# Hybrid convolution and attention layer with routed and shared mixture-of-experts

A Trainium2 kernel in raw Bass, and a series of changes to it. Each change is traced through the code, then its result is given.

The kernel runs eight token tiles of 128 rows through projections, a short causal convolution, windowed attention, an output projection and a router, then runs shared and routed expert jobs. Each engine has its own program, and hand-placed semaphores order the programs; in the front part every engine walks the tiles with `step(T, N, NN, B)`, working on the current, next, next-but-one and previous tile at once. SP loads `x` and the projection and expert weights, shifts the convolution input through `u_dram` and stores the shared results to `out2`. Pool computes the inverse square roots, stores `xn_dram` and `x1_dram`, scatters routing slots into `table`, gathers token rows into the two halves of `xg` and adds routed results into `out2` and `x1_dram`. PE multiplies and transposes into PSUM, and ACT and DVE read PSUM and do the elementwise work.

## The inputs

The reference program's inputs, by name, type and shape:

~~~text
x: float32 [1, 1024, 1024]
mix_norm_w: float32 [1, 1024]
w_in: float32 [1, 1024, 2304]
conv_w: float32 [1, 3, 512]
q_norm_w: float32 [1, 64]
k_norm_w: float32 [1, 64]
sinks: float32 [1, 8]
conv_out_norm_w: float32 [1, 512]
attn_out_norm_w: float32 [1, 512]
w_out: float32 [1, 1024, 1024]
ffn_norm_w: float32 [1, 1024]
w_router: float32 [1, 1024, 64]
router_bias: float32 [1, 64]
w_exp_gate: float32 [1, 64, 1024, 256]
w_exp_up: float32 [1, 64, 1024, 256]
w_exp_down: float32 [1, 64, 256, 1024]
w_sh_gate: float32 [1, 1024, 256]
w_sh_up: float32 [1, 1024, 256]
w_sh_down: float32 [1, 256, 1024]
~~~

## The kernel

This version passes the check below. Parts that the changes do not touch are left out, as marked.

~~~python
from contextlib import ExitStack
import concourse.bass as bass
from concourse import mybir
F32 = mybir.dt.float32
BF16 = mybir.dt.bfloat16
I32 = mybir.dt.int32
ALU = mybir.AluOpType
ACT = mybir.ActivationFunctionType
AX = mybir.AxisListType
P = 128
EPS = 1e-6
BIG = 1e30
SCALE_ROUTED = 2.5
class Tile:
    def __init__(self, t):
        self.t, self.par, self.buf, self.use = t, t % 2, (t + 1) % 3, t // 3 + 1
        self.rows = slice(t * P, (t + 1) * P)
def hymba_moe(nc, x, mix_norm_w, w_in, conv_w, q_norm_w, k_norm_w, sinks, conv_out_norm_w, attn_out_norm_w,
              w_out, ffn_norm_w, w_router, router_bias, w_exp_gate, w_exp_up, w_exp_down, w_sh_gate, w_sh_up,
              w_sh_down, out):
    S, D = x.shape[1], x.shape[2]
    DC = conv_w.shape[2]
    HD = q_norm_w.shape[1]
    NH = sinks.shape[1]
    DA = NH * HD
    DIN = w_in.shape[2]
    DKV = (DIN - 3 * DC - DA) // 2
    NKV = DKV // HD
    HP = NH // NKV
    NE = w_router.shape[2]
    FE = w_exp_gate.shape[3]
    NG, TOPG, TOPK = 8, 4, 8
    EG = NE // NG
    NT = S // P
    KT = D // P
    FT = FE // P
    assert NT == 8 and KT == 8 and NKV == 2 and DC == DA == 512 and FT == 2
    HB = P // 2
    JMAX = S * TOPK // P + NE // 2
    JT = JMAX + 6
    MIN_JOBS = S * TOPK // P
    NSLOT = 4
    NSH = NT
    SLOTW = 3 * KT * FE
    x2, out2 = x[0], out[0]
    mixw_d, convw_d = mix_norm_w[0], conv_w[0]
    with ExitStack() as ctx:
        def sb(name, shape, dt=F32):
            return ctx.enter_context(nc.sbuf_tensor(name, shape, dt))
        def sem(name):
            return ctx.enter_context(nc.semaphore(name))
        u_dram = nc.dram_tensor("u_dram", [S + 2, DC], F32).ap()
        xn_dram = nc.dram_tensor("xn_dram", [S, D], F32).ap()
        x1_dram = nc.dram_tensor("x1_dram", [S, D], F32).ap()
        table = nc.dram_tensor("slot_table", [NE * S, 2], F32).ap()
        psP = ctx.enter_context(nc.psum_tensor("psP", [P, 2, 512], F32))
        psT = ctx.enter_context(nc.psum_tensor("psT", [P, 8, 128], F32))
        psW = ctx.enter_context(nc.psum_tensor("psW", [P, 4, 512], F32))
        WIN = KT * DIN
        wts = sb("wts", [P, WIN + KT * D])
        w_in_sb = wts[:, 0:WIN].rearrange("p (k n) -> p k n", k=KT)
        w_out_sb = wts[:, WIN:WIN + KT * D].rearrange("p (k n) -> p k n", k=KT)
        assert WIN == 3 * SLOTW and KT * D >= SLOTW
        ident = sb("ident", [P, P])
        minus_half = sb("minus_half", [P, 16])
        ones_bf = sb("ones_bf", [P, P], BF16)
        tri_bf = sb("tri_bf", [P, P], BF16)
        upper_bf = sb("upper_bf", [NE, 2 * NE], BF16)
        gtri = sb("gtri", [P, NG, NG])
        bias = sb("bias", [P, NH, 2 * P])
        iota_j = sb("iota_j", [NE, 2 * JT])
        mixw = sb("mixw", [P, KT])
        outw = sb("outw", [P, KT])
        qw = sb("qw", [P, 1])
        kw = sb("kw", [P, 1])
        sink = sb("sink", [P, NH])
        convw = sb("convw", [P, 3, DC])
        ffnw = sb("ffnw", [P, D])
        rbias = sb("rbias", [P, NE])
        wr = sb("wr", [P, KT, NE])
        zrow = sb("zrow", [2, DC])
        one_col = sb("one_col", [P, 1])
        AREA = 14 * 1024
        area = sb("area", [P, AREA])
        at = [0]
        def cut(words):
            at[0] += words
            assert at[0] <= AREA
            return area[:, at[0] - words:at[0]]
        x_sb = cut(3 * D).rearrange("p (b n) -> p b n", b=3)
# ... lines 91 to 94 left out
        yT = xnT = cut(D).rearrange("p (k n) -> p k n", k=KT)
        ys = cut(DC + DA)
        y_conv, y_attn = ys[:, 0:DC], ys[:, DC:DC + DA]
        c_sb, h_sb, b_sb, q_sb = cut(DC), cut(DC), cut(DC), cut(DA)
        u1, u2 = cut(DC), cut(DC)
        setup = pT.rearrange("p h k -> p (h k)")
        dist_i = setup[:, 0:2 * P].bitcast(I32)
# ... lines 102 to 106 left out
        kv_sb = sb("kv_sb", [P, 2, 2 * DKV])
        u_sb = c_sb
        kn = sb("kn", [P, DKV])
        qT = sb("qT", [P, HP, P])
# ... lines 111 to 153 left out
        GUW = KT * FE
# ... lines 155 to 180 left out
        s_wout_ld = sem("wout_ld")
        s_init_st = sem("init_st")
        s_u_st = sem("u_st")
        s_u_ld = sem("u_ld")
        s_xn_st = sem("xn_st")
        x1_st = [sem(f"x1_st{b}") for b in range(2)]
# ... lines 187 to 250 left out
        r_ld = [sem(f"r_ld{b}") for b in range(2)]
        sh_st = [sem(f"sh_st{b}") for b in range(2)]
        win_ld = [sem(f"win_ld_{g}") for g in ("c", "h", "b", "q", "kv")]
        gu_ld = [sem(f"gu_ld{b}") for b in range(NSLOT)]
# ... lines 255 to 257 left out
        N_CONST = 11
        GROUPS = [("c", DC, DC), ("h", 2 * DC, DC), ("b", 0, DC), ("q", 3 * DC, DA), ("kv", 3 * DC + DA, 2 * DKV)]
        NGR = len(GROUPS)
        N_RT = NG + 17
        N_SL = 5
        CD = 13
        J_TAB = 3
        tiles = [Tile(t) for t in range(NT)]
        def front(step):
            for T in tiles:
                N = tiles[T.t + 1] if T.t + 1 < NT else None
                NN = tiles[T.t + 2] if T.t + 2 < NT else None
                step(T, N, NN, tiles[T.t - 1] if T.t else None)
        def routed_jobs(eng, c, jobs):
            pairs = eng.value_load(n_jobs[0:1, 2 + c:3 + c], min_val=MIN_JOBS // 2 - c, max_val=JMAX // 2)
            full = eng.value_load(n_jobs[0:1, 4 + c:5 + c], min_val=MIN_JOBS // 4 - c, max_val=JMAX // 4)
            with eng.Fori(0, full) as i:
                jobs(i * 2, (0, 1))
                jobs(i * 2 + 1, (0, 1))
            two = eng.alloc_register(f"two_{c}")
            eng.reg_load(two, n_jobs[0:1, 6 + c:7 + c])
            with eng.If_ne(two, 0):
                jobs(full * 2, (0, 1))
            one = eng.alloc_register(f"one_{c}")
            eng.reg_load(one, n_jobs[0:1, 8 + c:9 + c])
            with eng.If_ne(one, 0):
                jobs(pairs, (0,))
            return one
        def carry(eng):
            eng.sem_inc(carried[eng.engine], 1)
        def bc(ap, shape):
            return ap.to_broadcast(shape)
        block = ctx.enter_context(nc.Block())
        @block.sync
        def _(sp):
            def load_x(T):
                sp.dma_start(x_sb[:, T.buf], x2[T.rows, :]).then_inc(x_ld[T.buf], 16)
            load_x(tiles[0])
            for g, (_, c0, n) in enumerate(GROUPS):
                sp.dma_start(w_in_sb[:, :, c0:c0 + n], w_in[0].rearrange("(k p) n -> p k n", p=P)[:, :, c0:c0 + n]) \
                  .then_inc(win_ld[g], 16)
                if g == 2:
                    sp.wait_ge(s_const_pool, 15)
            load_x(tiles[1])
            sp.dma_start(w_out_sb, w_out[0].rearrange("(k p) n -> p k n", p=P)).then_inc(s_wout_ld, 16)
            load_x(tiles[2])
            sp.wait_ge(s_const_dve, 5)
            sp.dma_start(table.rearrange("(p q j) c -> p q (j c)", p=P, q=NE * S // (P * P)),
                         bc(tabT[:, 0:P, :].rearrange("p j c -> p (j c)").unsqueeze(1), [P, NE * S // (P * P), 2 * P])) \
              .then_inc(s_init_st, 16)
            sp.dma_start(u_dram[0:2, :], zrow[:, :]).then_inc(s_init_st, 16)
            sp.wait_ge(s_init_st, 32)
            def shift_u(T):
                sp.wait_ge(s_u_ready, T.t + 1)
                sp.dma_start(u_dram[T.t * P + 2:(T.t + 1) * P + 2, :], u_sb).then_inc(s_u_st, 16)
                sp.wait_ge(s_u_st, (T.t + 1) * 16)
                if T.t:
                    sp.wait_ge(s_conv, T.t * 6)
                sp.dma_start(u1, u_dram[T.t * P + 1:(T.t + 1) * P + 1, :]).then_inc(s_u_ld, 16)
                sp.dma_start(u2, u_dram[T.t * P:(T.t + 1) * P, :]).then_inc(s_u_ld, 16)
            shift_u(tiles[0])
            def step(T, N, NN, B):
                if B and NN:
                    sp.wait_ge(x1_st[B.par], (B.t // 2 + 1) * 16)
                    sp.wait_ge(s_xn_ready, T.t * 3)
                    load_x(NN)
                if N:
                    shift_u(N)
            front(step)
            def load_gu(slot, gate, up):
                w = wts[:, slot * SLOTW:slot * SLOTW + 2 * GUW]
                sp.dma_start(w[:, 0:GUW], gate.rearrange("(p k) f -> p (k f)", k=KT)).then_inc(gu_ld[slot], 16)
                sp.dma_start(w[:, GUW:2 * GUW], up.rearrange("(p k) f -> p (k f)", k=KT)).then_inc(gu_ld[slot], 16)
            def load_dn(slot, down):
                w = wts[:, slot * SLOTW + 2 * GUW:(slot + 1) * SLOTW]
                sp.dma_start(w, down.rearrange("(p k) f -> p (k f)", k=FT)).then_inc(dn_ld[slot], 16)
            def load_w(slot, gate, up, down):
                load_gu(slot, gate, up)
                load_dn(slot, down)
            sp.wait_ge(s_proj, NT * NGR)
            load_w(0, w_sh_gate[0], w_sh_up[0], w_sh_down[0])
            load_w(1, w_exp_gate[0, 0], w_exp_up[0, 0], w_exp_down[0, 0])
            load_w(2, w_exp_gate[0, 1], w_exp_up[0, 1], w_exp_down[0, 1])
            def shared_rows(j, par):
                sp.dma_start(xg[:, par], xn_dram[bass.ds(j * P, P), :]).then_inc(r_ld[par], 16)
            sp.wait_ge(s_x1_ready, NT)
            sp.wait_ge(s_xn_st, 16 * (NT - 1))
            sp.wait_ge(x1_st[0], 8 * NT)
            shared_rows(0, 0)
            shared_rows(1, 1)
            sp.wait_ge(s_xn_st, 16 * NT)
            sp.wait_ge(x1_st[1], 8 * NT)
            sp.wait_ge(s_pv, NT)
            load_w(3, w_exp_gate[0, 2], w_exp_up[0, 2], w_exp_down[0, 2])
            def shared_out(j, par):
                sp.wait_ge(s_y_ready, j + 1)
                sp.dma_start(out2[bass.ds(j * P, P), :], ysb[:, par]).then_inc(sh_st[par], 16)
            for j in range(NSH):
                if j + 2 < NSH:
# ... lines 357 to 360 left out
            def expert(w, e):
                return w[0, bass.ds(e, 1)].rearrange("a k f -> (a k) f")
# ... lines 363 to 381 left out
        def _(pool):
            def const(dst, src):
                pool.dma_start(dst, src, allow_slow_non_contiguous=True).then_inc(s_const_ld, 16)
# ... lines 385 to 391 left out
            def rsqrt(out_, in_, n, sem_, before):
                pool.wait_ge(sem_, before)
                nc.gpsimd.tensor_tensor(out_, in_, minus_half[:, 0:n], ALU.pow).then_inc(sem_, 1)
            def rsqrt_x(T):
                rsqrt(st_x[:, 2:3], st_x[:, 1:2], 1, s_x_rms, T.t * 2 + 1)
# ... lines 397 to 403 left out
            const(convw[:, :, :].rearrange("p k n -> p (k n)"), conv_w[0].rearrange("k n -> (k n)").partition_broadcast(P))
            const(ffnw[:, :], ffn_norm_w[0].partition_broadcast(P))
            const(rbias[:, :], router_bias[0].partition_broadcast(P))
            const(wr[:, :, :].rearrange("p k n -> p (k n)"), w_router[0].rearrange("(p k) n -> p (k n)", k=KT))
            nc.gpsimd.memset(ones_bf[:, :], 1.0).then_inc(s_const_pool, 1)
            nc.gpsimd.memset(tri_bf[:, :], 1.0).then_inc(s_const_pool, 1)
            nc.gpsimd.memset(upper_bf[:, :], 1.0).then_inc(s_const_pool, 1)
            nc.gpsimd.memset(gtri[:, :, :], 1.0).then_inc(s_const_pool, 1)
            pool.wait_ge(s_const_pool, 7)
            nc.gpsimd.affine_select(out=tri_bf[:, :], in_=tri_bf[:, :], compare_op=ALU.is_gt, fill=0.0, base=0,
                                    pattern=[[1, P]], channel_multiplier=-1).then_inc(s_const_pool, 1)
            nc.gpsimd.affine_select(out=upper_bf[:, 0:NE], in_=upper_bf[:, 0:NE], compare_op=ALU.is_gt, fill=0.0,
                                    base=0, pattern=[[1, NE]], channel_multiplier=-1).then_inc(s_const_pool, 1)
            nc.gpsimd.affine_select(out=upper_bf[:, NE:2 * NE], in_=upper_bf[:, NE:2 * NE], compare_op=ALU.is_ge,
                                    fill=0.0, base=0, pattern=[[1, NE]], channel_multiplier=-1) \
                .then_inc(s_const_pool, 1)
            nc.gpsimd.affine_select(out=gtri[:, :, :], in_=gtri[:, :, :], compare_op=ALU.is_gt, fill=0.0, base=0,
                                    pattern=[[1, NG], [-1, NG]], channel_multiplier=0).then_inc(s_const_pool, 1)
            nc.gpsimd.iota(dist_i, pattern=[[-P, 2], [-1, P]], base=P, channel_multiplier=1) \
                .then_inc(s_const_pool, 1)
            nc.gpsimd.iota(iota_ji, pattern=[[1, 2], [2, JT]], base=0, channel_multiplier=0).then_inc(s_const_pool, 1)
            nc.gpsimd.iota(eo_i, pattern=[[S, NE]], base=0, channel_multiplier=0).then_inc(s_const_pool, 1)
            nc.gpsimd.iota(tok_i[:, :, :], pattern=[[P, NT], [0, 8]], base=0, channel_multiplier=1) \
                .then_inc(s_const_pool, 1)
            def store(T):
                pool.wait_ge(s_xn_ready, (T.t + 1) * 3)
                pool.dma_start(xn_dram[T.rows, :], xn).then_inc(s_xn_st, 16)
                pool.dma_start(x1_dram[T.rows, :], x_sb[:, T.buf]).then_inc(x1_st[T.par], 16)
            def rsqrt_qk(T):
                rsqrt(st_q[:, 2, :], st_q[:, 1, :], NH + NKV, s_qk_norm, T.t * 8 + 5)
            def rsqrt_yc(T):
                rsqrt(st_y[:, 2, 0:1], st_y[:, 1, 0:1], 1, s_yc_rms, T.t * 2 + 1)
            def rsqrt_ya(T):
                rsqrt(st_y[:, 2, 1:2], st_y[:, 1, 1:2], 1, s_ya_rms, T.t * 2 + 1)
            def rsqrt_xn(T):
                rsqrt(st_n[:, 2:3], st_n[:, 1:2], 1, s_xn_ready, T.t * 3 + 1)
            def scatter_slots(t):
                if t == 0:
                    pool.wait_ge(s_init_st, 32)
                pool.wait_ge(s_slots, N_SL * (t + 1))
                for j in range(8):
                    n = t * 8 + j
                    pool.indirect_dma_start(out=table[:, :],
                                            out_offset=bass.IndirectOffsetOnAxis(ap=slot_i[:, n:n + 1], axis=0),
                                            in_=pay[:, t, j, :], in_offset=None).then_inc(s_sc_tab, 16)
            rsqrt_qk(tiles[0])
            rsqrt_x(tiles[1])
            rsqrt_yc(tiles[0])
            def step(T, N, NN, B):
                if B:
                    rsqrt_xn(B)
                    store(B)
                if T.t >= 2:
                    scatter_slots(T.t - 2)
                rsqrt_ya(T)
                if N:
                    rsqrt_qk(N)
                if NN:
                    rsqrt_x(NN)
                if N:
                    rsqrt_yc(N)
            front(step)
            rsqrt_xn(tiles[-1])
            store(tiles[-1])
            scatter_slots(NT - 2)
            scatter_slots(NT - 1)
            pool.wait_ge(s_sc_tab, 16 * NT * 8)
            pool.wait_ge(s_jobrow, 4)
            for b in range(2):
                pool.indirect_dma_start(out=tabT[0:JMAX, b * HB:(b + 1) * HB, :].rearrange("p j c -> p (j c)"),
                                        out_offset=None, in_=table.rearrange("(r j) c -> r (j c)", j=HB),
                                        in_offset=bass.IndirectOffsetOnAxis(ap=jobrow_i[:, b:b + 1], axis=0),
                                        bounds_check=NE * S // HB - 1, oob_is_err=False).then_inc(s_jobs_ld, 16)
            def gather(j, par, copies):
                pool.wait_ge(s_xg_t, j - 1)
                nc.gpsimd.tensor_copy(gidx[:, par:par + 1], tab_i[:, bass.ds(j - NSH, 1)]).then_inc(s_idx_cp, 1)
                pool.wait_ge(s_idx_cp, copies + 1)
                carry(pool)
                pool.indirect_dma_start(out=xg[:, par], out_offset=None, in_=xn_dram[:, :],
                                        in_offset=bass.IndirectOffsetOnAxis(ap=gidx[:, par:par + 1], axis=0),
                                        bounds_check=S - 1, oob_is_err=False).then_inc(g_ld[par], 16)
            def scatter(j, par, copies):
                nc.gpsimd.tensor_copy(sidx[0][:, par:par + 1], tab_i[0:HB, bass.ds(j - NSH, 1)]).then_inc(s_idx_cp, 1)
                nc.gpsimd.tensor_copy(sidx[1][:, par:par + 1], tabB_i[:, bass.ds(j - NSH, 1)]).then_inc(s_idx_cp, 1)
                pool.wait_ge(s_idx_cp, copies + 2)
                pool.wait_ge(s_y_ready, j + 1)
                for b in range(2):
                    r = slice(b * HB, (b + 1) * HB)
                    pool.wait_ge(s_added[b], (j - NSH) * 16)
                    carry(pool)
                    pool.indirect_dma_start(out=(out2, x1_dram)[b][:, :],
                                            out_offset=bass.IndirectOffsetOnAxis(ap=sidx[b][:, par:par + 1], axis=0),
                                            in_=ysb[r, par], in_offset=None, bounds_check=S - 1,
                                            oob_is_err=False, compute_op=ALU.add).then_inc(s_added[b], 16)
            pool.wait_ge(s_tab, 3)
            gather(NSH, 0, 0)
            gather(NSH + 1, 1, 1)
            gather(NSH + 2, 0, 2)
            gather(NSH + 3, 1, 3)
            pool.wait_ge(x1_st[0], 8 * NT)
            pool.wait_ge(x1_st[1], 8 * NT)
            for b in range(2):
                pool.wait_ge(sh_st[b], 8 * NSH)
            pool.wait_ge(s_n_jobs, 4)
            n = pool.value_load(n_jobs[0:1, 0:1], min_val=MIN_JOBS, max_val=JMAX)
            def jobs(i, ks):
                for k in ks:
                    j = i * 2 + (NSH + k)
                    gather(j + 4, k, i * 6 + (4 + 3 * k))
                    scatter(j, k, i * 6 + (5 + 3 * k))
            routed_jobs(pool, 0, jobs)
            pool.wait_ge(g_ld[0], ((n + 5) // 2) * 16)
            pool.wait_ge(g_ld[1], ((n + 4) // 2) * 16)
            for b in range(2):
                pool.wait_ge(s_added[b], n * 16)
            carry(pool)
            rows = 2 * P
            for a in range(S // rows):
                pool.dma_start(out2[a * rows:(a + 1) * rows, :].rearrange("(p r) n -> p (r n)", r=2),
                               x1_dram[a * rows:(a + 1) * rows, :].rearrange("(p r) n -> p (r n)", r=2),
                               accum_op=ALU.add, max_dma_last_dim=8192).then_inc(s_merged, 16)
            pool.wait_ge(s_merged, 16 * S // rows)
        @block.tensor
        def _(pe):
            def mm(out_, lhsT, rhs, start, stop):
                return nc.tensor.matmul(out_, lhsT, rhs, start=start, stop=stop)
            def t_x(T):
                pe.wait_ge(x_ld[T.buf], T.use * 16)
                if T.t == 1:
                    pe.wait_ge(s_uT_ready, 1)
                for k in range(KT):
                    i = nc.tensor.transpose(psT[:, k, :], x_sb[:, T.buf, k * P:(k + 1) * P], ident[:, :])
                i.then_inc(s_tx, 1)
            def project(T, g, ks=range(KT)):
                _, c0, n = GROUPS[g]
                bank = (NGR * T.t + g) % 2
                if 0 in ks:
                    if g == 0:
                        pe.wait_ge(s_uT_ready, T.t + 1)
                    if T.t or g >= 2:
                        pe.wait_ge(s_proj_out, T.t * NGR + (g - 1))
# ... lines 545 to 548 left out
            def t_qk(T):
                pe.wait_ge(s_qk_norm, (T.t + 1) * 8)
                for hp in range(HP):
                    nc.tensor.transpose(psW[:, 0, hp * P:(hp + 1) * P], qn[:, hp * P:(hp + 1) * P], ident[:, :])
                nc.tensor.transpose(psP[:, (NGR * T.t + 4) % 2, 2 * P:3 * P], kn[:, :], ident[:, :]).then_inc(s_tqk, 1)
# ... lines 554 to 601 left out
            def t_xn(T):
                pe.wait_ge(s_xn_ready, (T.t + 1) * 3)
                for k in range(KT):
                    i = nc.tensor.transpose(psT[:, k, :], xn[:, k * P:(k + 1) * P], ident[:, :])
                i.then_inc(s_txn, 1)
            def router(T):
                pe.wait_ge(s_xnT_ready, T.t + 1)
                for k in range(KT):
                    i = mm(psW[:, 1, 0:NE], xnT[:, k, :], wr[:, k, :], k == 0, k == KT - 1)
                i.then_inc(s_logits, 1)
            def position(T):
                pe.wait_ge(s_route, (T.t + 1) * N_RT)
                mm(psW[:, 1, 0:NE], ones_bf[:, :], msum[:, T.t, :], True, False)
                mm(psW[:, 1, 0:NE], tri_bf[:, :], m_all[:, T.t, :], False, False)
                mm(psW[:, 1, 0:NE], ones_bf[:, :], eo_bf[:, :], False, True).then_inc(s_position, 1)
            def step(T, N, NN, B):
                first = B is None
                if N:
                    project(N, 0, range(0, 6 if first else KT))
                if first:
                    t_qk(T)
                    project(N, 0, range(6, KT))
                    pe.wait_ge(s_qkT, 2)
                    project(N, 1)
                scores(T)
                if first:
                    project(N, 2)
                    project(N, 3, range(0, 3))
                elif N:
                    project(N, 1)
                if B:
                    t_xn(B)
                if B and N:
                    project(N, 2)
                t_p(T, first)
                if B and N:
                    project(N, 3, range(0, 3))
                if first:
                    project(N, 3, range(3, 5))
                p_v(T, first)
                if B:
                    router(B)
                if N:
                    project(N, 3, range(5 if first else 3, KT))
                    project(N, 4, range(0, 4))
                t_y(T)
                if N:
                    project(N, 4, range(4, KT))
                if first:
                    pe.wait_ge(s_wout_ld, 16)
                out_project(T, 0)
                if N:
                    t_qk(N)
                if B:
                    position(B)
                if NN:
                    t_x(NN)
                out_project(T, 1)
# ... lines 660 to 688 left out
            def t_h(j):
                pe.wait_ge(s_h_ready, j + 1)
                for f in range(FT):
                    i = nc.tensor.transpose(psW[:, 0, f * P:(f + 1) * P], hh[:, f * P:(f + 1) * P], ident[:, :])
                i.then_inc(s_th, 1)
# ... lines 694 to 722 left out
            TL = tiles[-1]
# ... lines 724 to 769 left out
            def jobs(i, ks):
                for k in ks:
                    r = i * 2 + k
                    was = pe.value_load(ring_i[0:1, bass.ds(r, 1)], min_val=0, max_val=NE)
                    now = pe.value_load(ring_i[0:1, bass.ds(r + 1, 1)], min_val=1, max_val=NE)
                    gate_up_halves(r + NSH, k, (now % NSLOT) * SLOTW)
                    down_halves(r + NSH - 1, (was % NSLOT) * SLOTW)
                    t_job(r + NSH + 2, k, g_ld, i + 2)
                    t_h(r + NSH)
# ... lines 779 to 782 left out
        def _(act):
            A = nc.scalar.activation
            def x_square(T):
                act.wait_ge(x_ld[T.buf], T.use * 16)
                A(junk[:, :], x_sb[:, T.buf], ACT.Square, accum_out=st_x[:, 0:1]).then_inc(s_x_sq, 1)
            def read_group(T, g):
                name, _, n = GROUPS[g]
                bank = (NGR * T.t + g) % 2
                dst = {"c": c_sb, "h": h_sb, "b": b_sb, "q": q_sb}.get(name)
                if name == "kv":
                    dst = kv_sb[:, T.par, :]
                if g == 0:
                    act.wait_ge(s_x_rms, (T.t + 1) * 2)
                if T.t:
                    if name == "c":
                        act.wait_ge(s_conv, T.t * 6)
                        act.wait_ge(s_u_st, T.t * 16)
                    if name == "h":
                        act.wait_ge(s_u_ready, T.t)
                    if name == "b":
                        act.wait_ge(s_conv, T.t * 6)
                    if name in "qkv":
                        act.wait_ge(s_qk_norm, T.t * 8)
                    if name == "kv":
                        act.wait_ge(s_pv, T.t)
                act.wait_ge(s_proj, T.t * NGR + g + 1)
                A(dst, psP[:, bank, 0:n], ACT.Copy, scale=st_x[:, 2:3]).then_inc(s_proj_out, 1)
            def read_qk(T):
                act.wait_ge(s_tqk, T.t + 1)
                if T.t:
                    act.wait_ge(s_scores, T.t)
                A(qT.rearrange("p h n -> p (h n)"), psW[:, 0, :], ACT.Copy, scale=qw[:, 0:1]).then_inc(s_qkT, 1)
                A(kT[:, T.par, :], psP[:, (NGR * T.t + 4) % 2, 2 * P:3 * P], ACT.Copy, scale=kw[:, 0:1]).then_inc(s_qkT, 1)
            def exps(T, first):
                a = P if first else 0
                act.wait_ge(s_soft, (T.t + 1) * 5)
                for h in range(NH):
                    A(s_sb[:, h, a:2 * P], s_sb[:, h, a:2 * P], ACT.Exp, bias=st_s[:, 2, h:h + 1],
                      accum_out=st_s[:, 4, h:h + 1]).then_inc(s_exps, 1)
                A(st_s[:, 5, :], st_s[:, 3, :], ACT.Exp).then_inc(s_exps, 1)
            def read_p(T, first):
                act.wait_ge(s_pt, T.t + 1)
                if first:
                    act.wait_ge(s_init_st, 32)
                    act.wait_ge(s_const_dve, CD + 3 + NH)
                    A(pT[:, :, :].rearrange("p (h a) k -> p h a k", a=2)[:, :, 1, :],
                      psW[:, :, :].rearrange("p b (a c k) -> p (b a) c k", a=2, c=2)[:, :, 1, :], ACT.Copy) \
                        .then_inc(s_pT_ready, 1)
                else:
                    act.wait_ge(s_pv, T.t)
                    A(pT.rearrange("p h k -> p (h k)"), psW[:, :, :].rearrange("p b n -> p (b n)"), ACT.Copy) \
                        .then_inc(s_pT_ready, 1)
            def y_conv_square(T):
                act.wait_ge(s_conv, (T.t + 1) * 6)
                A(junk[:, 0:DC], y_conv, ACT.Square, accum_out=st_y[:, 0, 0:1]).then_inc(s_yc_sq, 1)
            def y_conv_scale(T):
                act.wait_ge(s_yc_rms, (T.t + 1) * 2)
                A(y_conv, y_conv, ACT.Copy, scale=st_y[:, 2, 0:1]).then_inc(s_yc_scaled, 1)
            def y_attn_square(T):
                act.wait_ge(s_o_norm, (T.t + 1) * 3)
                A(junk[:, DC:2 * DC], y_attn, ACT.Square, accum_out=st_y[:, 0, 1:2]).then_inc(s_ya_sq, 1)
            def y_attn_scale(T):
                act.wait_ge(s_ya_rms, (T.t + 1) * 2)
                A(y_attn, y_attn, ACT.Copy, scale=st_y[:, 2, 1:2]).then_inc(s_ya_scaled, 1)
            def x1_square(T):
                act.wait_ge(s_x1_ready, T.t + 1)
                A(junk[:, :], x_sb[:, T.buf], ACT.Square, accum_out=st_n[:, 0:1]).then_inc(s_x1_sq, 1)
            def read_xn(T):
                act.wait_ge(s_txn, T.t + 1)
                act.wait_ge(s_outproj, T.t + 1)
                A(xnT, psT[:, :, :], ACT.Copy).then_inc(s_xnT_ready, 1)
            def sigmoid(T):
                act.wait_ge(s_logits, T.t + 1)
                act.wait_ge(s_yT_ready, T.t + 1)
                A(sc[:, :], psW[:, 1, 0:NE], ACT.Sigmoid).then_inc(s_sigm, 1)
            def step(T, N, NN, B):
                first = B is None
                if B:
                    x1_square(B)
                if N:
                    read_group(N, 0)
                if first:
                    y_conv_square(T)
                    y_conv_scale(T)
                    read_group(N, 1)
                exps(T, first)
                if B and N:
                    read_group(N, 1)
                if B:
                    read_xn(B)
                if N:
                    read_group(N, 2)
                read_p(T, first)
                y_attn_square(T)
                if B:
                    sigmoid(B)
                y_attn_scale(T)
                if N:
                    read_group(N, 3)
                    read_group(N, 4)
                if NN:
                    x_square(NN)
                if N:
                    read_qk(N)
                    y_conv_square(N)
                    y_conv_scale(N)
# ... lines 889 to 895 left out
            TL = tiles[-1]
# ... lines 897 to 899 left out
            def silu(j, par):
                act.wait_ge(s_gu, j + 1)
                if not (isinstance(j, int) and j == 0):
                    act.wait_ge(s_h_ready, j)
                A(sg, psP[:, par, 0:FE], ACT.Silu).then_inc(s_silu, 1)
            def read_h(j):
                act.wait_ge(s_th, j + 1)
                if not (isinstance(j, int) and j == 0):
                    act.wait_ge(s_down, j)
                A(hT.rearrange("p f n -> p (f n)"), psW[:, 0, 0:FE], ACT.Copy).then_inc(s_hT_ready, 1)
            def read_y(j, par, static):
                act.wait_ge(s_down, j + 1)
                if static:
                    act.wait_ge(sh_st[0], 8 * NSH)
                    act.wait_ge(sh_st[1], 8 * NSH)
                else:
                    act.wait_ge(s_added[0], (j - (NSH + 1)) * 16)
# ... lines 917 to 928 left out
            def jobs(i, ks):
                for k in ks:
                    j = i * 2 + (NSH + 2 + k)
                    silu(j, k)
                    read_y(j - 1, 1 - k, False)
                    read_h(j)
# ... lines 935 to 940 left out
        def _(dve):
            V = nc.vector
            def mean_eps(tmp, src, n, sem_):
                V.tensor_scalar(tmp, src, 1.0 / n, EPS, ALU.mult, ALU.add).then_inc(sem_, 1)
            def constants():
                dve.wait_ge(s_const_pool, 15)
                V.memset(one_col[:, :], 1.0).then_inc(s_const_dve, 1)
                V.memset(zrow[:, :], 0.0).then_inc(s_const_dve, 1)
                V.memset(msum[:, 0, :], 0.0).then_inc(s_const_dve, 1)
                V.memset(tabT[:, :, 0], float(S)).then_inc(s_const_dve, 1)
                V.memset(tabT[:, :, 1], 0.0).then_inc(s_const_dve, 1)
                V.tensor_copy(iota_j[:, :], iota_ji).then_inc(s_const_dve, 1)
                V.memset(eo_bf[:, :], 0.0).then_inc(s_const_dve, 1)
                dve.wait_ge(s_const_dve, 7)
                V.tensor_copy(eo_bf[0:1, :], eo_i[0:1, :]).then_inc(s_const_dve, 1)
                V.tensor_scalar(iota_p[:, 0:1], tok_i[:, 0, 0:1], 2.0, None, ALU.mult).then_inc(s_const_dve, 1)
                V.tensor_scalar(iota_p[:, 1:2], tok_i[:, 0, 0:1], 2.0, 1.0, ALU.mult, ALU.add).then_inc(s_const_dve, 1)
                V.memset(nb2[:, 0:1], 1.0).then_inc(s_const_dve, 1)
                V.tensor_copy(pay[:, :, :, 0], tok_i[:, :, :]).then_inc(s_const_dve, 1)
                V.tensor_copy(dist, dist_i).then_inc(s_const_dve, 1)
                dve.wait_ge(s_const_dve, CD)
                V.tensor_scalar(far, dist, 0.0, -BIG, ALU.is_lt, ALU.mult).then_inc(s_const_dve, 1)
                V.tensor_scalar(far_b, dist, float(P), -BIG, ALU.is_ge, ALU.mult).then_inc(s_const_dve, 1)
                dve.wait_ge(s_const_dve, CD + 2)
                V.tensor_tensor(far, far, far_b, ALU.add).then_inc(s_const_dve, 1)
                dve.wait_ge(s_const_dve, CD + 3)
                for h in range(NH):
                    V.scalar_tensor_tensor(out=bias[:, h, :], in0=dist, scalar=-(2.0 ** (-8.0 * (h + 1) / NH)),
                                           in1=far, op0=ALU.mult, op1=ALU.add).then_inc(s_const_dve, 1)
                dve.wait_ge(s_const_dve, CD + 3 + NH)
                dve.wait_ge(s_const_ld, 16 * N_CONST)
            def x_rms(T):
                dve.wait_ge(s_x_sq, T.t + 1)
                mean_eps(st_x[:, 1:2], st_x[:, 0:1], D, s_x_rms)
            def read_uT(T):
                dve.wait_ge(s_tx, T.t + 1)
                if T.t:
                    dve.wait_ge(s_proj, T.t * NGR)
                V.tensor_tensor(uT, psT[:, :, :], bc(mixw[:, :].unsqueeze(2), [P, KT, P]), ALU.mult) \
                 .then_inc(s_uT_ready, 1)
            def u_mul(T):
                dve.wait_ge(s_proj_out, T.t * NGR + 2)
                V.tensor_tensor(u_sb, c_sb, h_sb, ALU.mult).then_inc(s_u_ready, 1)
            def conv(T):
                dve.wait_ge(s_u_ld, (T.t + 1) * 32)
                dve.wait_ge(s_u_ready, T.t + 1)
                b = T.t * 6
                V.tensor_tensor(u2, u2, convw[:, 0, :], ALU.mult).then_inc(s_conv, 1)
                V.tensor_tensor(u1, u1, convw[:, 1, :], ALU.mult).then_inc(s_conv, 1)
                dve.wait_ge(s_conv, b + 2)
                V.tensor_tensor(u2, u2, u1, ALU.add).then_inc(s_conv, 1)
                dve.wait_ge(s_conv, b + 3)
                V.tensor_tensor(u1, u_sb, convw[:, 2, :], ALU.mult).then_inc(s_conv, 1)
                dve.wait_ge(s_conv, b + 4)
                V.tensor_tensor(u2, u2, u1, ALU.add).then_inc(s_conv, 1)
            def conv_gate(T):
                dve.wait_ge(s_conv, T.t * 6 + 5)
                dve.wait_ge(s_proj_out, T.t * NGR + 3)
                if T.t:
                    dve.wait_ge(s_ty, T.t)
                V.tensor_tensor(y_conv, u2, b_sb, ALU.mult).then_inc(s_conv, 1)
            def y_conv_rms(T):
                dve.wait_ge(s_yc_sq, T.t + 1)
                mean_eps(st_y[:, 1, 0:1], st_y[:, 0, 0:1], DC, s_yc_rms)
            def qk_norm(T):
                k = kv_sb[:, T.par, 0:DKV]
                b = T.t * 8
                dve.wait_ge(s_proj_out, T.t * NGR + NGR)
                if T.t:
                    dve.wait_ge(s_tqk, T.t)
                V.tensor_tensor(dsq[:, :], q_sb, q_sb, ALU.mult).then_inc(s_qk_norm, 1)
                dve.wait_ge(s_qk_norm, b + 1)
                V.tensor_reduce(st_q[:, 0, 0:NH], dsq[:, :].rearrange("p (h d) -> p h d", h=NH), AX.X, ALU.add) \
                 .then_inc(s_qk_norm, 1)
                dve.wait_ge(s_qk_norm, b + 2)
                V.tensor_tensor(dsq[:, 0:DKV], k, k, ALU.mult).then_inc(s_qk_norm, 1)
                dve.wait_ge(s_qk_norm, b + 3)
                V.tensor_reduce(st_q[:, 0, NH:NH + NKV], dsq[:, 0:DKV].rearrange("p (h d) -> p h d", h=NKV), AX.X,
                                ALU.add).then_inc(s_qk_norm, 1)
                dve.wait_ge(s_qk_norm, b + 4)
                mean_eps(st_q[:, 1, :], st_q[:, 0, :], HD, s_qk_norm)
                dve.wait_ge(s_qk_norm, b + 6)
                V.tensor_tensor(qn.rearrange("p (h v d) -> p v h d", h=HP, v=NKV),
# ... lines 1024 to 1061 left out
            def y_attn_rms(T):
                dve.wait_ge(s_ya_sq, T.t + 1)
                mean_eps(st_y[:, 1, 1:2], st_y[:, 0, 1:2], DA, s_ya_rms)
# ... lines 1065 to 1070 left out
            def x1_add(T):
                dve.wait_ge(s_outproj, T.t + 1)
                V.tensor_tensor(x_sb[:, T.buf], psW[:, 2:4, :].rearrange("p a n -> p (a n)"), x_sb[:, T.buf], ALU.add) \
                 .then_inc(s_x1_ready, 1)
# ... lines 1075 to 1123 left out
            def read_pos(T):
                dve.wait_ge(s_position, T.t + 1)
                V.scalar_tensor_tensor(out=addr[:, :], in0=psW[:, 1, 0:NE], scalar=1.0,
                                       in1=m_all[:, T.t, :], op0=ALU.add,
                                       op1=ALU.mult).then_inc(s_pos_ready, 1)
# ... lines 1129 to 1143 left out
            def step(T, N, NN, B):
                first = B is None
                if B:
                    x1_add(B)
                    xn_make(B)
                soft_a(T, first)
                soft_b(T, first)
                if N:
                    u_mul(N)
                    conv(N)
                o_norm(T)
                y_attn_rms(T)
                if B:
                    route(B)
                read_yT(T)
                if N:
                    qk_norm(N)
                if NN:
                    x_rms(NN)
                if B:
                    read_pos(B)
                if NN:
                    read_uT(NN)
                if N:
                    conv_gate(N)
                if B:
                    slots(B)
                if N:
                    y_conv_rms(N)
# ... lines 1173 to 1183 left out
            def read_xT(j, par):
                dve.wait_ge(s_xg_t, j + 1)
                if not (isinstance(j, int) and j < 2):
                    dve.wait_ge(s_gu, j - 1)
                V.tensor_copy(xT[par], psT[:, :, :]).then_inc(s_xT_ready, 1)
# ... lines 1189 to 1197 left out
            TL = tiles[-1]
# ... lines 1199 to 1259 left out
            def read_shared(j, par):
                dve.wait_ge(s_down, j + 1)
                if j >= 2:
                    dve.wait_ge(sh_st[par], 16 * (j // 2))
                V.tensor_copy(ysb[:, par], psW[:, 2:4, :].rearrange("p a n -> p (a n)")).then_inc(s_y_ready, 1)
            def loaded(ld, e, n):
                for sl in range(NSLOT):
                    loads = (e + (NSLOT - sl)) // NSLOT
                    dve.wait_ge(ld[sl], (loads + (1 >> loads)) * n)
# ... lines 1269 to 1304 left out
            def jobs(i, ks):
                for k in ks:
                    r = i * 2 + (2 + k)
                    h_mul(r + NSH, k, tab_w[:, bass.ds(r, 1)])
                    read_xT(r + (NSH + 2), k)
                    copy_dn(r)
                    copy_gu(r + 2, k)
            routed_jobs(dve, 1, jobs)
_INS = ["x", "mix_norm_w", "w_in", "conv_w", "q_norm_w", "k_norm_w", "sinks", "conv_out_norm_w", "attn_out_norm_w",
        "w_out", "ffn_norm_w", "w_router", "router_bias", "w_exp_gate", "w_exp_up", "w_exp_down", "w_sh_gate",
        "w_sh_up", "w_sh_down"]
def kernel(**inputs):
# ... lines 1317 to 1322 left out
    for name in _INS:
        a = _np.ascontiguousarray(inputs[name])
        arrays[f"in_{name}_dram"] = a
        args.append(nc.dram_tensor(f"in_{name}_dram", a.shape, _mybir.dt.from_np(a.dtype), kind="ExternalInput").ap())
    shape = inputs["x"].shape
    args.append(nc.dram_tensor("out_0_dram", shape, _mybir.dt.from_np(_np.dtype("float32")),
                               kind="ExternalOutput").ap())
    hymba_moe(nc, *args)
    r = _run(nc, [arrays], core_ids=[0])
    return r.results[0]["out_0_dram"]
~~~

## The check

Each version is built for the chip and then run in the instruction-level simulator with its race detector on. The run must end, and the outputs must be finite and agree with the reference within bounds. A version can fail by a data race (a PSUM bank conflict among them), a semaphore race, a deadlock, NaN or inf, wrong values, a read of memory that it has not written, or a refusal by the build. The simulator fills memory that was never written with NaN and refuses most reads of bytes that still belong to an earlier tile.

## Change 1, to the kernel above

~~~diff
--- before.py
+++ after.py
@@ -502,8 +502,6 @@
             gather(NSH + 3, 1, 3)
             pool.wait_ge(x1_st[0], 8 * NT)
             pool.wait_ge(x1_st[1], 8 * NT)
-            for b in range(2):
-                pool.wait_ge(sh_st[b], 8 * NSH)
             pool.wait_ge(s_n_jobs, 4)
             n = pool.value_load(n_jobs[0:1, 0:1], min_val=MIN_JOBS, max_val=JMAX)
             def jobs(i, ks):
~~~

The change deletes the Pool waits on `sh_st[0]` and `sh_st[1]` that stood between the first four gathers and the routed job loop. Two things are to be checked: whether every `shared_out` store to `out2` has landed before the first `scatter` adds into `out2`, and whether each `gather` in `jobs` still writes `xg[:, par]` only after the earlier contents of that half have been read.

`shared_out` stores eight blocks to `out2`, four per `sh_st` semaphore, so 4 x 16 = 64 = `8 * NSH` on both means that all have landed. The first `scatter` has j = NSH = 8 and still executes `pool.wait_ge(s_y_ready, j + 1)`, a count of 9. `read_shared` gives one count per shared job, eight of them; counts above eight belong to routed jobs, whose results ACT takes in `read_y`. ACT's loop calls `read_y(j - 1, 1 - k, False)` from job 9 on, so job 8 is read ahead of it in the static form, behind `act.wait_ge(sh_st[0], 8 * NSH)` and the same line for `sh_st[1]`. The ninth count follows every store.

A `gather` for job j refills the half of `xg` that job j - 2 used, and it opens with `pool.wait_ge(s_xg_t, j - 1)`. That semaphore counts transposed jobs, as `read_xT` shows by waiting for `j + 1`. The first one in `jobs` is for job 12 and waits for 11, which covers jobs 0 to 10. PE has read job 10's rows by then, and this wait stands unchanged.

Verdict: it passes the check.

Result: the version passed the check.

## Change 2, on top of change 1

~~~diff
--- before.py
+++ after.py
@@ -49,7 +49,6 @@
             return ctx.enter_context(nc.sbuf_tensor(name, shape, dt))
         def sem(name):
             return ctx.enter_context(nc.semaphore(name))
-        u_dram = nc.dram_tensor("u_dram", [S + 2, DC], F32).ap()
         xn_dram = nc.dram_tensor("xn_dram", [S, D], F32).ap()
         x1_dram = nc.dram_tensor("x1_dram", [S, D], F32).ap()
         table = nc.dram_tensor("slot_table", [NE * S, 2], F32).ap()
@@ -305,16 +304,18 @@
             sp.dma_start(table.rearrange("(p q j) c -> p q (j c)", p=P, q=NE * S // (P * P)),
                          bc(tabT[:, 0:P, :].rearrange("p j c -> p (j c)").unsqueeze(1), [P, NE * S // (P * P), 2 * P])) \
               .then_inc(s_init_st, 16)
-            sp.dma_start(u_dram[0:2, :], zrow[:, :]).then_inc(s_init_st, 16)
-            sp.wait_ge(s_init_st, 32)
             def shift_u(T):
                 sp.wait_ge(s_u_ready, T.t + 1)
-                sp.dma_start(u_dram[T.t * P + 2:(T.t + 1) * P + 2, :], u_sb).then_inc(s_u_st, 16)
-                sp.wait_ge(s_u_st, (T.t + 1) * 16)
                 if T.t:
                     sp.wait_ge(s_conv, T.t * 6)
-                sp.dma_start(u1, u_dram[T.t * P + 1:(T.t + 1) * P + 1, :]).then_inc(s_u_ld, 16)
-                sp.dma_start(u2, u_dram[T.t * P:(T.t + 1) * P, :]).then_inc(s_u_ld, 16)
+                    sp.wait_ge(s_u_st, T.t * 16)
+                sp.dma_start(u1[1:P, :], u_sb[0:P - 1, :]).then_inc(s_u_ld, 16)
+                sp.dma_start(u2[2:P, :], u_sb[0:P - 2, :]).then_inc(s_u_ld, 16)
+                sp.dma_start(u1[0:1, :], zrow[1:2, :]).then_inc(s_u_ld, 16)
+                sp.dma_start(u2[0:2, :], zrow[:, :]).then_inc(s_u_ld, 16)
+                sp.wait_ge(s_u_ld, (T.t + 1) * 64)
+                if T.t + 1 < NT:
+                    sp.dma_start(zrow[:, :], u_sb[P - 2:P, :]).then_inc(s_u_st, 16)
             shift_u(tiles[0])
             def step(T, N, NN, B):
                 if B and NN:
@@ -439,7 +440,9 @@
                 rsqrt(st_n[:, 2:3], st_n[:, 1:2], 1, s_xn_ready, T.t * 3 + 1)
             def scatter_slots(t):
                 if t == 0:
-                    pool.wait_ge(s_init_st, 32)
+                    pool.wait_ge(s_init_st, 16)
+                if t + 3 < NT:
+                    pool.wait_ge(s_u_ld, 64 * (t + 4))
                 pool.wait_ge(s_slots, N_SL * (t + 1))
                 for j in range(8):
                     n = t * 8 + j
@@ -821,7 +824,7 @@
             def read_p(T, first):
                 act.wait_ge(s_pt, T.t + 1)
                 if first:
-                    act.wait_ge(s_init_st, 32)
+                    act.wait_ge(s_init_st, 16)
                     act.wait_ge(s_const_dve, CD + 3 + NH)
                     A(pT[:, :, :].rearrange("p (h a) k -> p h a k", a=2)[:, :, 1, :],
                       psW[:, :, :].rearrange("p b (a c k) -> p (b a) c k", a=2, c=2)[:, :, 1, :], ACT.Copy) \
@@ -980,7 +983,7 @@
                 dve.wait_ge(s_proj_out, T.t * NGR + 2)
                 V.tensor_tensor(u_sb, c_sb, h_sb, ALU.mult).then_inc(s_u_ready, 1)
             def conv(T):
-                dve.wait_ge(s_u_ld, (T.t + 1) * 32)
+                dve.wait_ge(s_u_ld, (T.t + 1) * 64)
                 dve.wait_ge(s_u_ready, T.t + 1)
                 b = T.t * 6
                 V.tensor_tensor(u2, u2, convw[:, 0, :], ALU.mult).then_inc(s_conv, 1)
~~~

The change drops `u_dram`, builds `u1` and `u2` by SBUF copies from `u_sb` with `zrow` carrying two rows between tiles, and adjusts the waits. Two things are to be checked: whether `zrow` holds the previous tile's last two `u_sb` rows whenever `shift_u` copies from it, and whether `s_u_ld` can reach `64 * (t + 4)` without Pool work queued behind that wait in `scatter_slots`.

DVE zeroes `zrow` in its second memset, which `sp.wait_ge(s_const_dve, 5)` covers, so tile 0 copies zeros. Each tile issues four copies, 4 x 16 = 64, and SP waits for `(T.t + 1) * 64` before it rewrites `zrow` from `u_sb[P - 2:P, :]`, when its readers are done. The next tile waits for `s_u_st` at `T.t * 16`. ACT refills `c_sb`, which is `u_sb`, behind the same count, so `zrow` holds the previous tile's rows. `s_init_st` now totals 16, all from the table fill, as both lowered waits ask.

`scatter_slots(t)` runs in Pool's step T.t = t + 2, and `64 * (t + 4)` completes with `shift_u(N)` of SP's same step. Where an NN exists, SP first needs `x1_st` and `s_xn_ready` for B; `rsqrt_xn(B)` and `store(B)` stand above the wait. `u_mul(N)` needs groups 0 and 1, scaled by the previous Pool step's `rsqrt_x(NN)`. Behind the wait are `rsqrt_ya(T)`, `rsqrt_qk(N)`, `rsqrt_x(NN)` and `rsqrt_yc(N)`, whose users come after `read_group(N, 1)` on ACT and `u_mul(N)` on DVE. The count arrives.

Verdict: it passes the check.

Result: the version passed the check.

## Change 3, on top of change 1

~~~diff
--- before.py
+++ after.py
@@ -440,6 +440,8 @@
             def scatter_slots(t):
                 if t == 0:
                     pool.wait_ge(s_init_st, 32)
+                if t + 3 < NT:
+                    pool.wait_ge(s_u_ld, 32 * (t + 4))
                 pool.wait_ge(s_slots, N_SL * (t + 1))
                 for j in range(8):
                     n = t * 8 + j
@@ -487,6 +489,8 @@
                 nc.gpsimd.tensor_copy(sidx[1][:, par:par + 1], tabB_i[:, bass.ds(j - NSH, 1)]).then_inc(s_idx_cp, 1)
                 pool.wait_ge(s_idx_cp, copies + 2)
                 pool.wait_ge(s_y_ready, j + 1)
+                for b in range(2):
+                    pool.wait_ge(sh_st[b], 8 * NSH)
                 for b in range(2):
                     r = slice(b * HB, (b + 1) * HB)
                     pool.wait_ge(s_added[b], (j - NSH) * 16)
~~~

The change makes `scatter_slots` wait on `s_u_ld` for early tiles and makes every `scatter` wait for `sh_st[0]` and `sh_st[1]`. Two things are to be checked: whether `s_u_ld` reaches `32 * (t + 4)` without Pool instructions issued after that wait, and whether both `sh_st` semaphores reach `8 * NSH` without depending on a `scatter` held by the new wait.

`scatter_slots(t)` runs in Pool's step T.t = t + 2. Two loads of 16 per tile make `32 * (t + 4)` complete with tile t + 3, which SP shifts as `shift_u(N)` in its own step T. Where an NN exists, SP first waits for `x1_st[B.par]` and `s_xn_ready`; Pool issues `rsqrt_xn(B)` and `store(B)` above the new wait. `shift_u(N)` then needs `u_mul(N)`, fed by `read_group(N, 0)` and `read_group(N, 1)`, whose scale comes from the previous Pool step's `rsqrt_x(NN)`, and `s_conv` up to `conv_gate` of T, one DVE step earlier. Behind the wait stand `rsqrt_ya(T)`, `rsqrt_qk(N)`, `rsqrt_x(NN)` and `rsqrt_yc(N)`. Their users follow `read_group(N, 1)` on ACT and `u_mul(N)` on DVE, so the loads need none of them.

The eight `shared_out` stores put 4 x 16 = 64 = `8 * NSH` on each `sh_st`. Each waits for `s_y_ready` at `j + 1`, at most 8, which `read_shared` supplies after `s_down` and the earlier store of the same half. The `s_added` wait in `read_y` belongs to routed jobs. The shared stores drain without a `scatter`, and the new wait opens.

Verdict: it passes the check.

Result: the version passed the check.

## Change 4, on top of change 3

~~~diff
--- before.py
+++ after.py
@@ -440,8 +440,6 @@
             def scatter_slots(t):
                 if t == 0:
                     pool.wait_ge(s_init_st, 32)
-                if t + 3 < NT:
-                    pool.wait_ge(s_u_ld, 32 * (t + 4))
                 pool.wait_ge(s_slots, N_SL * (t + 1))
                 for j in range(8):
                     n = t * 8 + j
~~~

The change removes the wait on `s_u_ld` from `scatter_slots`, leaving its waits on `s_init_st` and `s_slots`. Two things are to be checked: whether those two waits order each indirect write to `table` after the initial fill and after `slot_i` and `pay` are written, and whether the buffers that `shift_u` loads, `u1` and `u2`, are kept safe without Pool waiting for those loads.

The fill of `table` and the zero-row store each add 16 to `s_init_st`, so `pool.wait_ge(s_init_st, 32)` at t = 0 needs both in full, and Pool's program order carries it to later tiles. `pool.wait_ge(s_slots, N_SL * (t + 1))` asks for all five counts of every tile up to t, so DVE's slot work for tile t is complete. Column 0 of `pay` is written in `constants`, which waits for `s_const_dve` at `CD + 3 + NH` before it ends. The removed count came from SP's loads into `u1` and `u2`, which write neither `table`, `slot_i` nor `pay`. Both orders stand without it.

`shift_u` loads `u1` and `u2` after `sp.wait_ge(s_conv, T.t * 6)`, six DVE operations per earlier tile, the sixth being the read of `u2` in `conv_gate`. It also waits for `s_u_st` at `(T.t + 1) * 16`, so the rows of `u_dram` have landed before they are read. `conv` waits for `s_u_ld` at `(T.t + 1) * 32`, both loads of its tile, before multiplying. SP as writer and DVE as reader are held apart in both directions.

Verdict: it passes the check.

Result: the version passed the check.

## Change 5, to the kernel above

~~~diff
--- before.py
+++ after.py
@@ -439,7 +439,9 @@
                 rsqrt(st_n[:, 2:3], st_n[:, 1:2], 1, s_xn_ready, T.t * 3 + 1)
             def scatter_slots(t):
                 if t == 0:
-                    pool.wait_ge(s_init_st, 32)
+                    pool.wait_ge(s_init_st, 16)
+                if t + 3 < NT:
+                    pool.wait_ge(s_u_ld, 64 * (t + 4))
                 pool.wait_ge(s_slots, N_SL * (t + 1))
                 for j in range(8):
                     n = t * 8 + j
~~~

The change lowers the `s_init_st` wait in `scatter_slots` from 32 to 16 and adds a wait there for `s_u_ld` at 64 per tile. Two things are to be checked: whether the whole initial fill of `table` has landed before the first indirect write to it, and whether `s_u_ld` reaches `64 * (t + 4)` without Pool work that follows the wait.

Two DMAs, the fill of `table` and the zero rows of `u_dram`, add 16 each to `s_init_st`. A count of 16 can mix their increments, and the Trainium skill's page "DMA: Bandwidth & Descriptors" says that an intermediate count does not tell which bytes have landed. The fill is ordered by another line: SP passes `sp.wait_ge(s_init_st, 32)` before its first `shift_u`, so any count of `s_u_ld` that Pool waits for comes after the whole fill. This place holds.

`shift_u` still issues two loads, 32 per tile. `scatter_slots(0)`, in Pool's step for T.t = 2, asks for 256 = 8 x 32, the loads of all eight tiles. Through its own step 2, SP has shifted tiles 0 to 3, which makes 128. Its step 3 begins with `sp.wait_ge(x1_st[B.par], (B.t // 2 + 1) * 16)`, which is 32 on `x1_st[0]` for B = tile 2. The store of tile 0 gave 16; the next 16 come from `store(B)` in Pool's step 3, behind the held `scatter_slots(0)`. Pool waits for SP's loads and SP for Pool's store, so neither count rises again.

Verdict: it deadlocks.

Result: the version deadlocked.

~~~text
DeadlockException: Deadlock detected!
simulate(): machine quiescent with 6 timeline(s) still parked — deadlock:
  Core 0: SP waits for PL, PL waits for SP.
  The program has branches, so an instruction said to be still to come may never run.
  Core 0: SP is stuck at I-96 (EventSemaphore, just before kernel.py:294): x1_st0 (Sem109) is 16 and must be >= 32. PL I-422 (DMACopy, kernel.py:431) would add 16, but comes 23 instructions after I-385, where PL is stuck; 2 more instructions would add to it.
  Core 0: PL is stuck at I-385 (EventSemaphore, just before kernel.py:448): u_ld (Sem107) is 128 and must be >= 256. SP I-102 (DMACopy, kernel.py:316) would add 16, but comes 4 instructions after I-96, where SP is stuck; 7 more instructions would add to it.
[cut]
~~~

## Change 6, on top of change 3

~~~diff
--- before.py
+++ after.py
@@ -490,8 +490,6 @@
                 pool.wait_ge(s_idx_cp, copies + 2)
                 pool.wait_ge(s_y_ready, j + 1)
                 for b in range(2):
-                    pool.wait_ge(sh_st[b], 8 * NSH)
-                for b in range(2):
                     r = slice(b * HB, (b + 1) * HB)
                     pool.wait_ge(s_added[b], (j - NSH) * 16)
                     carry(pool)
~~~

The change removes from `scatter` the waits on `sh_st[0]` and `sh_st[1]`, leaving those on `s_idx_cp`, `s_y_ready` and `s_added`. Two things are to be checked: whether `s_y_ready` at `j + 1` for a routed job implies that all `shared_out` stores to `out2` have landed, and whether the `s_added` waits keep successive accumulating scatters into `out2` and `x1_dram` apart.

The first `scatter` has j = NSH = 8 and waits for `s_y_ready` at 9. Eight counts are the shared jobs' `read_shared`; those above belong to routed jobs, taken by ACT in `read_y`. The loop's `read_y(j - 1, 1 - k, False)` starts at job 9, so job 8 is read ahead of it in the static form, which waits for `sh_st[0]` and `sh_st[1]` at `8 * NSH` = 64. Four `shared_out` stores of 16 on each semaphore make exactly 64. All eight stores have landed before the ninth count, and later counts follow on ACT's queue.

For each b, `scatter` executes `pool.wait_ge(s_added[b], (j - NSH) * 16)` before its DMA, and each DMA adds 16. Job 10 waits for 32, so jobs 8 and 9 have landed in full on that semaphore. `(out2, x1_dram)[b]` gives each semaphore its own destination, so at most one `scatter` DMA at a time is in flight per tensor. The plain stores of `x1_dram` are covered by Pool's `x1_st` waits at `8 * NT` ahead of the loop. Successive adds stay apart.

Verdict: it passes the check.

Result: the version passed the check.
